# A change to a kernel

A Trainium2 kernel in raw Bass. Each change is traced through the code before it is run; then its result is given, and at the end why.

## The inputs

From the reference program:

~~~python
D_MODEL = 1024
BATCH = 1
SEQ = 512
DEPTH = 2
N_MIXERS = 2
HEAD_DIM = 64
SWA_Q_HEADS = D_MODEL // HEAD_DIM
SWA_KV_HEADS = SWA_Q_HEADS // 4
SWA_GROUP = SWA_Q_HEADS // SWA_KV_HEADS
SWA_WINDOW = 128
FOX_HEADS = D_MODEL // HEAD_DIM
BLOCK = 128
ROPE_THETA = 500000.0
ROT_DIM = HEAD_DIM // 4
N_EXPERTS = 16
N_GROUPS = 4
EXPERTS_PER_GROUP = N_EXPERTS // N_GROUPS
TOP_K = 2
D_EXPERT = D_MODEL // 4
ALPHA = (2.0 * DEPTH) ** 0.25
BETA = (8.0 * DEPTH) ** -0.25
LN_EPS = 1e-5
NEG = -1e30
N_SWA_LAYERS = (DEPTH + 1) // 2
N_FOX_LAYERS = DEPTH // 2
SWA_IN = (SWA_Q_HEADS + 2 * SWA_KV_HEADS) * HEAD_DIM
FOX_IN = 3 * FOX_HEADS * HEAD_DIM + FOX_HEADS
kernel_name = "hybrid_swa_sink_fox_deepnorm_group_moe"
_drawn_inputs = setup_inputs
def setup_inputs(seed: int = 0) -> dict:
    key = jax.random.key(seed)
    ks = jax.random.split(key, 20)
    f32 = jnp.float32
    nrm = lambda k, shape, s: jax.random.normal(k, shape, f32) * s
    qk_cols_swa = (SWA_Q_HEADS + SWA_KV_HEADS) * HEAD_DIM
    v_cols_swa = SWA_KV_HEADS * HEAD_DIM
    swa_w_in = jnp.concatenate([
        nrm(ks[1], (N_SWA_LAYERS, D_MODEL, qk_cols_swa), D_MODEL ** -0.5),
        nrm(ks[2], (N_SWA_LAYERS, D_MODEL, v_cols_swa), D_MODEL ** -0.5 * BETA)], axis=-1)
    fox_hd = FOX_HEADS * HEAD_DIM
    fox_w_in = jnp.concatenate([
        nrm(ks[5], (N_FOX_LAYERS, D_MODEL, 2 * fox_hd), D_MODEL ** -0.5),
        nrm(ks[6], (N_FOX_LAYERS, D_MODEL, fox_hd), D_MODEL ** -0.5 * BETA),
        nrm(ks[7], (N_FOX_LAYERS, D_MODEL, FOX_HEADS), 0.5 * D_MODEL ** -0.5)], axis=-1)
    return {
        "x": jax.random.normal(ks[0], (BATCH, SEQ, D_MODEL), f32),
        "ln_gain": 1.0 + nrm(ks[3], (DEPTH, 2, D_MODEL), 0.02),
        "ln_bias": nrm(ks[4], (DEPTH, 2, D_MODEL), 0.02),
        "swa_w_in": swa_w_in,
        "swa_sinks": nrm(ks[8], (N_SWA_LAYERS, SWA_Q_HEADS), 0.5),
        "swa_w_o": nrm(ks[9], (N_SWA_LAYERS, SWA_Q_HEADS * HEAD_DIM, D_MODEL), (SWA_Q_HEADS * HEAD_DIM) ** -0.5 * BETA),
        "fox_w_in": fox_w_in,
        "fox_b_f": jax.random.uniform(ks[10], (N_FOX_LAYERS, FOX_HEADS), f32, 1.0, 6.0),
        "fox_w_o": nrm(ks[11], (N_FOX_LAYERS, fox_hd, D_MODEL), fox_hd ** -0.5 * BETA),
        "w_router": nrm(ks[12], (D_MODEL, N_EXPERTS), D_MODEL ** -0.5),
        "b_router": nrm(ks[13], (N_EXPERTS,), 0.01),
        "w_gate": nrm(ks[14], (DEPTH, N_EXPERTS, D_MODEL, D_EXPERT), D_MODEL ** -0.5),
        "w_up": nrm(ks[15], (DEPTH, N_EXPERTS, D_MODEL, D_EXPERT), D_MODEL ** -0.5),
        "w_down": nrm(ks[16], (DEPTH, N_EXPERTS, D_EXPERT, D_MODEL), D_EXPERT ** -0.5 * BETA),
    }
def setup_inputs(seed=0):
    import zlib
    import numpy as np
    out = dict(_drawn_inputs(seed))
    spreads = {}
    factors = {'swa_sinks': 7.719}
    for name, (base, spread) in spreads.items():
        noise = np.random.default_rng([zlib.crc32(name.encode()), seed]).standard_normal(out[name].shape)
        drawn = base * np.exp(spread * noise) if base else spread * noise
        out[name] = __import__('jax').numpy.asarray(drawn.astype(out[name].dtype))
    for name, factor in factors.items():
        out[name] = (out[name] * factor).astype(out[name].dtype)
    return out
~~~

## The kernel

This version passes the check below. Parts that the changes do not touch are left out, as marked.

~~~python
import concourse.bass as bass
from concourse import mybir
from contextlib import ExitStack
P = 128
SEQ, D = 512, 1024
HD = 64
NH = D // HD
NKV = NH // 4
WINDOW = 128
NT = SEQ // P
KC = D // P
BLK = 512
NE, NG, TOPK = 16, 4, 2
EPG = NE // NG
F = D // 4
FC = F // P
ROT = HD // 4
DEPTH = 2
ALPHA = (2.0 * DEPTH) ** 0.25
LN_EPS = 1e-5
SCALE = HD ** -0.5
NEG = -1e30
CAP = 96
OVF = (SEQ * TOPK - 1) // CAP
SLOTS = (NE + OVF) * CAP
PAIRS = NH // 2
UNITS = NH * NT
RING = 4
SLOT_WORDS = KC * BLK + FC * D
IN_BLOCKS = (3, 6)
OUT_BLOCKS = 2
IN_USE = (0, IN_BLOCKS[0] + OUT_BLOCKS + NE)
OUT_USE = tuple(IN_USE[l] + IN_BLOCKS[l] for l in range(DEPTH))
IN_ORDER = ((0, 1, 2), (4, 5, 0, 1, 2, 3))
EXP_USE = tuple(OUT_USE[l] + OUT_BLOCKS for l in range(DEPTH))
def trunk(nc, x, ln_gain, ln_bias, swa_w_in, swa_sinks, swa_w_o, fox_w_in, fox_b_f, fox_w_o,
          w_router, b_router, w_gate, w_up, w_down, rope, out):
    fp32, fp32r, bf16, i32, u32 = mybir.dt.float32, mybir.dt.float32r, mybir.dt.bfloat16, mybir.dt.int32, mybir.dt.uint32
    ALU = mybir.AluOpType
    ACT = mybir.ActivationFunctionType
    X = mybir.AxisListType.X
    ctx = ExitStack()
    with ctx:
        def sb(name, shape, dt=fp32):
            return ctx.enter_context(nc.sbuf_tensor(name, shape, dt))
        base = -(-nc.sbuf_base // 32) * 32
        xres = sb("xres", [P, NT, D])
        xT = sb("xT", [P, KC, SEQ])
        ring = sb("ring", [P, RING, SLOT_WORDS])
        lnp = sb("lnp", [P, 2, D])
        ident = sb("ident", [P, P])
        before = sb("before", [P, P])
        ones = sb("ones", [P, P])
        before_b = sb("before_b", [P, P], bf16)
        ones_b = sb("ones_b", [P, P], bf16)
        asn_b = sb("asn_b", [P, NT * NE], bf16)
# ... lines 57 to 62 left out
        wf = sb("wf", [P, KC, NH])
# ... lines 64 to 74 left out
        pos = sb("pos", [P, NT, 2], u32)
        ovf_id = sb("ovf_id", [1, OVF + 1], i32)
        arena_at = -(-nc.sbuf_base // 32) * 32
        arena = sb("arena", [P, 15700])
        def area(at, n, pattern=None, **kw):
            a = arena[:, at:at + n]
            return a.rearrange(pattern, **kw) if pattern else a
        QT = area(0, PAIRS * SEQ, "p (h t) -> p h t", h=PAIRS)
        KT = area(4096, PAIRS * SEQ, "p (h t) -> p h t", h=PAIRS)
        V = area(8192, NT * D, "p (t n) -> p t n", t=NT)
# ... lines 85 to 87 left out
        tok = area(6144, 2 * BLK, "p (b n) -> p b n", b=2)
        V0 = area(7168, NT * F, "p (t n) -> p t n", t=NT)
        zeros = area(14352, D)
        cb = lnp[:, :, :].rearrange("p b (h n) -> p b h n", h=2)
        fz = area(12288, 4 * SEQ, "p (k n) -> p k n", k=4)
        def small(at, *shape):
            n = 1
            for s in shape:
                n *= s
            a = area(at, n)
            if len(shape) == 2:
                return a.rearrange("p (a b) -> p a b", a=shape[0])
            if len(shape) == 3:
                return a.rearrange("p (a b c) -> p a b c", a=shape[0], b=shape[1])
            return a
# ... lines 103 to 120 left out
        hsb = area(6656, 2 * F, "p (b n) -> p b n", b=2)
        hT = area(7168, 2 * FC * CAP, "p (b c n) -> p b c n", b=2, c=FC)
        ysb = area(7680, 2 * D, "p (b n) -> p b n", b=2)
        gy = area(9728, 4 * D, "p (b k n) -> p b k n", b=2, k=2)
        xT_at = base + 4 * NT * D
        ring_at = xT_at + 4 * KC * SEQ
        attn_high = nc.alloc_sbuf_tensor_at("attn_high", [P, KC, SEQ], fp32r, offset=xT_at)
        attn_low = nc.alloc_sbuf_tensor_at("attn_low", [P, KC, SEQ], fp32r, offset=arena_at)
        def behind_block(name, slot, shape):
            return nc.alloc_sbuf_tensor_at(name, shape, fp32r, offset=ring_at + 4 * (slot * SLOT_WORDS + KC * BLK))
        xlow = nc.alloc_sbuf_tensor_at("xlow", [P, KC, SEQ], fp32r, offset=xT_at)
        xhigh = [behind_block(f"xhigh{i}", 2 + i, [P, KC // 2, SEQ]) for i in range(2)]
        x0_high = nc.alloc_sbuf_tensor_at("x0_high", [P, KC, SEQ], fp32r, offset=arena_at + 4 * 8192)
        halves = [behind_block(f"high{i}", i, [P, KC // 2, BLK]) for i in range(RING)]
        lows = [nc.alloc_sbuf_tensor_at(f"low{i}", [P, KC, BLK], fp32r, offset=ring_at + 4 * i * SLOT_WORDS) for i in range(RING)]
        def split(use, pair, c):
            return slot_in(use)[:, c, :], halves[2 * pair + c // 4][:, c % 4, :], lows[use % RING][:, c, :]
        wsplit = [behind_block(f"wsplit{i}", i, [P, 2, KC, P]) for i in range(2)]
        bank = [ctx.enter_context(nc.psum_tensor(f"bank{i}", [P, 512], fp32)) for i in range(8)]
        xs = nc.dram_tensor("xs", [SLOTS, D], fp32).ap()
        ys = nc.dram_tensor("ys", [SLOTS, D], fp32).ap()
        cd = nc.dram_tensor("cd", [NH, SEQ], fp32).ap()
# ... lines 143 to 145 left out
        def S(name):
            if name not in sems:
                sems[name] = ctx.enter_context(nc.semaphore(name))
            return sems[name]
        def chain(eng, name):
            n = [0]
            def link(ins):
                n[0] += 1
                ins.then_inc(S(name), 1)
                eng.wait_ge(S(name), n[0])
            return link
        def slot_in(k):
            return ring[:, k % RING, 0:KC * BLK].rearrange("p (c n) -> p c n", c=KC)
        def slot_down(k):
            return ring[:, k % RING, KC * BLK:SLOT_WORDS].rearrange("p (c n) -> p c n", c=FC)
        def weights_here(eng, k, more=0):
            eng.wait_ge(S(f"w_loaded{k % RING}"), ring_count(k) + more)
        def n_dmas(k):
            return 3 if any(EXP_USE[l] <= k < EXP_USE[l] + NE for l in range(DEPTH)) else 1
        def ring_count(k):
            return 16 * sum(n_dmas(j) for j in range(k % RING, k + 1, RING))
        OV_STEPS = 11
        UNIT = [(hp, n, half) for hp in range(PAIRS) for n in (3, 0, 2, 1) for half in range(2)]
        GROUPS = (IN_BLOCKS[0] * NT, 4 * 4 + 2 * NT)
        def s_bank(u):
            return bank[(0, 1, 2, 7)[u % 4]]
        block = ctx.enter_context(nc.Block())
        @block.sync
        def _(eng):
            def load_x(t):
                eng.dma_start(xres[:, t, :], x[0, t * P:(t + 1) * P, :]).then_inc(S(f"x_in{t}"), 16)
            load_x(0)
            def wait_used(k):
                l = 0 if k < IN_USE[1] else 1
                if k < OUT_USE[l]:
                    j = k - IN_USE[l]
                    eng.wait_ge(S(f"proj_done{l}"), 4 * (j + 1) if l == 0 else max(2 * NT, 4 * (j + 1)))
                elif k < EXP_USE[l]:
                    eng.wait_ge(S(f"wo_done{l}"), OUT_BLOCKS * (NT - 1) + k - OUT_USE[l] + 1)
                else:
                    eng.wait_ge(S(f"y_done{l}"), k - EXP_USE[l] + 1)
            def load_block(k, src):
                if k >= RING:
                    wait_used(k - RING)
                eng.dma_start(slot_in(k), src.rearrange("(c p) n -> p c n", p=P)).then_inc(S(f"w_loaded{k % RING}"), 16)
            def load_expert(s, w, e, sem):
                load_gate_up(s, w, e, sem)
                load_down(s, w, e, sem)
            def load_gate_up(s, w, e, sem):
                gu = slot_in(s)
                eng.dma_start(gu[:, :, 0:F], w_gate[w, e].rearrange("(c p) f -> p c f", p=P)).then_inc(sem, 16)
                eng.dma_start(gu[:, :, F:2 * F], w_up[w, e].rearrange("(c p) f -> p c f", p=P)).then_inc(sem, 16)
            def load_down(s, w, e, sem):
                eng.dma_start(slot_down(s), w_down[w, e].rearrange("(c p) n -> p c n", p=P)).then_inc(sem, 16)
# ... lines 200 to 250 left out
        def _(eng):
            link = chain(eng, "pool_step")
            link(eng.memset(ident[:, :], 0.0))
            eng.affine_select(out=ident[:, :], in_=ident[:, :], compare_op=ALU.not_equal, fill=1.0,
                              base=0, pattern=[[-1, P]], channel_multiplier=1).then_inc(S("ident"), 1)
            eng.wait_ge(S("ident"), 1)
            link(eng.memset(ones[:, :], 1.0))
            link(eng.affine_select(out=before[:, :], in_=ones[:, :], compare_op=ALU.is_ge, fill=0.0,
                                   base=-1, pattern=[[1, P]], channel_multiplier=-1))
            link(eng.memset(band[:, :, :], 0.0))
            link(eng.memset(causal_b[:, :], 0.0))
# ... lines 262 to 268 left out
            link(eng.iota(jo[:, :], [[1, OVF]], base=0, channel_multiplier=0, allow_small_or_imprecise_dtypes=True))
            link(eng.iota(places[:, :], [[1, CAP]], base=0, channel_multiplier=0, allow_small_or_imprecise_dtypes=True))
            link(eng.memset(mhalf[:, :], -0.5))
            link(eng.tensor_copy(before_b[:, :], before[:, :]))
            link(eng.tensor_copy(ones_b[:, :], ones[:, :]))
            link(eng.tensor_copy(ident_b[:, :], ident[:, :]))
            link(eng.tensor_copy(causal_b[:, SEQ - P:SEQ], band[:, 1, :]))
            eng.memset(zeros, 0.0).then_inc(S("consts"), 1)
# ... lines 277 to 284 left out
            def load_norm(l, w):
                eng.dma_start(lnp[:, 0, :], ln_gain[l, w].partition_broadcast(P)).then_inc(S("ln_in"), 16)
                eng.dma_start(lnp[:, 1, :], ln_bias[l, w].partition_broadcast(P)).then_inc(S("ln_in"), 16)
# ... lines 288 to 297 left out
            def load_bias(hp):
                eng.dma_start(cb[:, hp % 2, :, :], cd[2 * hp:2 * hp + 2].partition_broadcast(P)).then_inc(S(f"cb_in{hp % 2}"), 16)
# ... lines 300 to 332 left out
                def gather(t):
                    if t >= 2:
                        eng.wait_ge(S(f"mixed{l}"), t - 1)
                    for k in range(TOPK):
                        eng.indirect_dma_start(gy[:, t % 2, k, :], None, ys,
                                               bass.IndirectOffsetOnAxis(ap=pos[:, t, k:k + 1], axis=0)).then_inc(S(f"gy_in{l}{t % 2}"), 16)
# ... lines 339 to 342 left out
        def _(eng):
            def turn_x(t, a):
                if a == "in":
                    eng.wait_ge(S(f"x_in{t}"), 16)
                else:
                    eng.wait_ge(S(f"x_ready{a}"), t + 1)
                if t >= 1:
                    eng.wait_ge(S(f"xt_act{a}"), t)
                    eng.wait_ge(S(f"xt_dve{a}"), t)
                for c in range(KC):
                    mm = eng.transpose(bank[3 + c // 4][:, (c % 4) * P:(c % 4 + 1) * P],
                                       xres[:, t, c * P:(c + 1) * P], ident[:, :])
                mm.then_inc(S(f"xt_done{a}"), 1)
            eng.wait_ge(S("ident"), 1)
            turn_x(0, "in")
            for l in range(DEPTH):
                def xT_here(a, t):
                    eng.wait_ge(S(f"xt_act{a}"), t + 1)
                    eng.wait_ge(S(f"xt_dve{a}"), t + 1)
                def three(out, ah, al, wh, wl, c):
                    eng.matmul(out, ah, wh, start=(c == 0), stop=False)
                    eng.matmul(out, ah, wl, start=False, stop=False)
                    return eng.matmul(out, al, wh, start=False, stop=(c == KC - 1))
                def project(k, lhs, rhs, use):
                    if k >= 2:
                        eng.wait_ge(S(f"proj_free{l}{k % 2}"), k // 2)
                    weights_here(eng, use)
                    for c in range(KC):
                        mm = eng.matmul(bank[k % 2][:, :], lhs(c), rhs(c), start=(c == 0), stop=(c == KC - 1))
                    mm.then_inc(S(f"proj_done{l}"), 1)
                if l == 0:
                    def turn_heads(k):
                        eng.wait_ge(S("roped"), k + 1)
                        if k >= 2:
                            eng.wait_ge(S("qkT_free"), k - 1)
                        for i in range(4):
                            mm = eng.transpose(bank[5 + k % 2][:, i * P:(i + 1) * P], tok[:, k % 2, i * P:(i + 1) * P], ident[:, :])
                        mm.then_inc(S("qkT_done"), 1)
                    for j in range(IN_BLOCKS[0]):
                        for t in range(NT):
# ... lines 383 to 386 left out
                            for c in range(KC):
# ... lines 388 to 393 left out
                                mm = three(bank[k % 2][:, :], x0_high[:, c, cols], xlow[:, c, cols], wh, wl, c)
                            mm.then_inc(S(f"proj_done{l}"), 1)
                            if k >= 1:
                                turn_heads(k - 1)
                    turn_heads(GROUPS[0] - 1)
                    eng.wait_ge(S("qkT_free"), GROUPS[0])
                else:
                    turn_x(0, "01")
                    for t in range(NT):
                        xT_here("01", t)
                        for b in range(2):
                            if b == 1 and t + 1 < NT:
                                turn_x(t + 1, "01")
                            w = slot_in(IN_USE[1] + b)
                            project(2 * t + b, lambda c: xT[:, c, t * P:(t + 1) * P], lambda c: w[:, c, :], IN_USE[1] + b)
                        if t == 0:
                            eng.wait_ge(S("const_in"), 96)
                        for c in range(KC):
                            mm = eng.matmul(bank[7][0:NH, t * P:(t + 1) * P], wf[:, c, :], xT[:, c, t * P:(t + 1) * P],
                                            start=(c == 0), stop=(c == KC - 1))
                        mm.then_inc(S("forget"), 1)
                    eng.wait_ge(S("x_high"), NT)
                    eng.wait_ge(S("x_low"), NT)
                    for g in range(4 * 4):
                        k = 2 * NT + g
                        eng.wait_ge(S(f"proj_free{l}{k % 2}"), k // 2)
                        eng.wait_ge(S("w_high"), g + 1)
                        eng.wait_ge(S("w_low"), g + 1)
                        for c in range(KC):
                            xh, xl = xhigh[c // 4][:, c % 4, :], xlow[:, c, :]
                            wh, wl = wsplit[g % 2][:, 0, c, :], wsplit[g % 2][:, 1, c, :]
                            mm = three(bank[k % 2][:, :], wh, wl, xh, xl, c)
                        mm.then_inc(S(f"proj_done{l}"), 1)
                    for b in range(2):
                        eng.wait_ge(S(f"proj_free{l}{b}"), GROUPS[1] // 2)
                def keys(n):
                    return (max(n - 1, 0), n + 1) if l == 0 else (0, n + 1)
# ... lines 431 to 474 left out
                def route(t):
                    xT_here(f"{l}0", t)
                    if t == 0:
                        eng.wait_ge(S("const_in"), 96)
                    for c in range(KC):
                        mm = eng.matmul(bank[7][:, t * NE:(t + 1) * NE], xT[:, c, t * P:(t + 1) * P], wr[:, c, :],
                                        start=(c == 0), stop=(c == KC - 1))
                    mm.then_inc(S(f"logits{l}"), 1)
# ... lines 483 to 504 left out
                def turn_rows(b):
                    for c in range(KC):
                        mm = eng.transpose(bank[c // 4][:, (c % 4) * P:(c % 4) * P + CAP], xe[0:CAP, b, c * P:(c + 1) * P], ident[0:CAP, 0:CAP])
                    return mm
                def gate_up(b, use):
                    w = slot_in(use)
                    for c in range(KC):
                        mm = eng.matmul(bank[2 + b][0:CAP, :], xeT[:, b, c, :], w[:, c, :], start=(c == 0), stop=(c == KC - 1))
                    return mm
                def turn_h(b):
                    for c in range(FC):
                        mm = eng.transpose(bank[4][:, c * P:c * P + CAP], hsb[0:CAP, b, c * P:(c + 1) * P], ident[0:CAP, 0:CAP])
                    return mm
                def down(b, use):
                    w = slot_down(use)
                    for half in range(2):
                        for c in range(FC):
                            mm = eng.matmul(bank[5 + half][0:CAP, :], hT[:, b, c, :], w[:, c, half * BLK:(half + 1) * BLK],
                                            start=(c == 0), stop=(c == FC - 1))
                    return mm
# ... lines 525 to 539 left out
                def down_of(e, b, use, reused):
                    eng.wait_ge(S(f"hT_ready{l}"), e + 1)
                    if reused:
                        eng.wait_ge(S(f"y_act{l}"), e)
                        eng.wait_ge(S(f"y_dve{l}"), e)
                    down(b, use).then_inc(S(f"y_done{l}"), 1)
# ... lines 546 to 577 left out
        def _(eng):
            def evac_x(a, t):
                eng.wait_ge(S(f"xt_done{a}"), t + 1)
                eng.copy(xT[:, 0:4, t * P:(t + 1) * P], bank[3][:, :].rearrange("p (c n) -> p c n", c=4)).then_inc(S(f"xt_act{a}"), 1)
            def high_weights(g):
                use = IN_USE[1] + 2 + g // 4
                weights_here(eng, use)
                if g >= 2:
                    eng.wait_ge(S("proj_done1"), 2 * NT + g - 1)
                eng.copy(wsplit[g % 2][:, 0, :, :], slot_in(use)[:, :, (g % 4) * P:(g % 4 + 1) * P]).then_inc(S("w_high"), 1)
            def in_weights_high(p):
                j = p // KC
                w, high, _ = split(j, j % 2, p % KC)
                weights_here(eng, j)
                if j >= 2:
                    eng.wait_ge(S("proj_done0"), NT * (j - 1))
                eng.copy(high, w).then_inc(S("in_high"), 1)
            def x_high(t):
                eng.wait_ge(S("xt_donein"), t + 1)
                for half in range(2):
                    ins = eng.copy(x0_high[:, 4 * half:4 * half + 4, t * P:(t + 1) * P],
                                   bank[3 + half][:, :].rearrange("p (c n) -> p c n", c=4))
                ins.then_inc(S("xt_actin"), 1)
# ... lines 601 to 603 left out
            for l in range(DEPTH):
# ... lines 605 to 623 left out
                else:
                    eng.wait_ge(S("fz_abs"), 1)
                    eng.activation(fz[0:NH, 1, :], fz[0:NH, 1, :], ACT.Exp, scale=-1.0).then_inc(S("act_step"), 1)
                    eng.wait_ge(S("act_step"), 1)
                    eng.activation(fz[0:NH, 1, :], fz[0:NH, 1, :], ACT.Ln, bias=1.0).then_inc(S("fz_ln"), 1)
                    for g in range(4 * 4):
                        k = 2 * NT + g
                        if g % 2 == 0:
                            eng.wait_ge(S("proj_done1"), k + 1)
                            j, i = k // 4 - 2, k % 4
                            dst = QT[:, 4 * j + i, :] if j < 2 else KT[:, 4 * (j - 2) + i, :]
                            eng.copy(dst, bank[0][:, :]).then_inc(S("proj_free10"), 1)
                        if g + 2 < 4 * 4:
                            high_weights(g + 2)
                def expo(u):
                    hp, n, half = UNIT[u]
                    nk = P * (min(n, 1) + 1) + 1 if l == 0 else P * (n + 1)
                    eng.wait_ge(S(f"sp_ready{l}"), u + 1)
                    eng.activation(sp[:, u % 4, 0:nk], sp[:, u % 4, 0:nk], ACT.Exp, bias=nmax[:, u % 8:u % 8 + 1], scale=-1.0,
                                   accum_out=rsum[:, u % 8:u % 8 + 1]).then_inc(S(f"exp_done{l}"), 1)
                def out_weights_high(p):
                    w, high, _ = split(OUT_USE[l] + p // KC, p // KC, p % KC)
                    weights_here(eng, OUT_USE[l] + p // KC)
                    eng.copy(high, w).then_inc(S(f"out_high{l}"), 1)
                def out_high_part(k):
                    hp, n, _ = UNIT[2 * k]
                    eng.wait_ge(S(f"pv_done{l}"), 2 * k + 2)
                    eng.copy(attn_high[:, hp, n * P:(n + 1) * P], bank[5 + k % 2][:, 0:P]).then_inc(S(f"aT_high{l}"), 1)
# ... lines 652 to 674 left out
                def load_rows(e, b):
                    eng.dma_start(xe[0:CAP, b, :], xs_t[e]).then_inc(S(f"xe_in{l}{b}"), 16)
                def store_rows(e, b):
                    eng.wait_ge(S(f"y_dve{l}"), e + 1)
                    eng.wait_ge(S(f"y_act{l}"), e + 1)
                    eng.dma_start(ys_t[e], ysb[0:CAP, b, :]).then_inc(S(f"y_stored{l}{b}"), 16)
                def evac_rows(e, b):
                    eng.wait_ge(S(f"xeT_done{l}"), e + 1)
                    eng.copy(xeT[:, b, 0:4, :], bank[0][:, :].rearrange("p (c n) -> p c n", c=4)[:, :, 0:CAP]).then_inc(S(f"xeT_act{l}"), 1)
                def silu(e, b):
                    eng.wait_ge(S(f"gu_done{l}"), e + 1)
                    eng.activation(ssb[0:CAP, b, :], bank[2 + b][0:CAP, 0:F], ACT.Silu).then_inc(S(f"silu{l}"), 1)
                def evac_y(e, b, stored):
                    eng.wait_ge(S(f"y_done{l}"), e + 1)
                    if stored is not None:
                        eng.wait_ge(S(f"y_stored{l}{b}"), stored)
                    eng.copy(ysb[0:CAP, b, 0:BLK], bank[5][0:CAP, :]).then_inc(S(f"y_act{l}"), 1)
# ... lines 692 to 722 left out
                with eng.If(n_ovf > 0):
                    eng.wait_ge(S(f"y_stored{l}0"), 16 * NE // 2)
                    with eng.Fori(0, OVF) as j:
                        eng.wait_ge(S(f"ov_turn{l}"), OV_STEPS * (j + 1) + 1)
                        eng.copy(xeT[:, 0, 0:4, :], bank[0][:, :].rearrange("p (c n) -> p c n", c=4)[:, :, 0:CAP]).then_inc(S(f"ov_turn{l}"), 1)
                        eng.wait_ge(S(f"ov_turn{l}"), OV_STEPS * (j + 1) + 4)
                        eng.activation(ssb[0:CAP, 0, :], bank[2][0:CAP, 0:F], ACT.Silu).then_inc(S(f"ov_turn{l}"), 1)
                        eng.wait_ge(S(f"ov_turn{l}"), OV_STEPS * (j + 1) + 9)
                        eng.copy(ysb[0:CAP, 0, 0:BLK], bank[5][0:CAP, :]).then_inc(S(f"ov_turn{l}"), 1)
                def state_high(t):
                    evac_x(f"{l}1", t)
                    eng.wait_ge(S(f"xt_act{l}1"), t + 1)
                    eng.wait_ge(S(f"xt_dve{l}1"), t + 1)
                    for half in range(2):
                        ins = eng.copy(xhigh[half][:, :, t * P:(t + 1) * P], xT[:, 4 * half:4 * half + 4, t * P:(t + 1) * P])
                    ins.then_inc(S("x_high"), 1)
                if l + 1 < DEPTH:
                    state_high(0)
                    for t in range(NT):
                        if t == NT - 1:
                            high_weights(0)
                            high_weights(1)
                        for b in range(2):
                            eng.wait_ge(S("proj_done1"), 2 * t + b + 1)
                            eng.copy(V[:, t, b * BLK:(b + 1) * BLK], bank[b][:, :]).then_inc(S(f"proj_free1{b}"), 1)
                            if b == 0 and t + 1 < NT:
                                state_high(t + 1)
        @block.vector
        def _(eng):
            link = chain(eng, "dve_step")
            def evac_x_tile(a, t):
                eng.wait_ge(S(f"xt_done{a}"), t + 1)
                eng.tensor_copy(xT[:, 4:8, t * P:(t + 1) * P], bank[4][:, :].rearrange("p (c n) -> p c n", c=4)).then_inc(S(f"xt_dve{a}"), 1)
            def low_weights(g):
                use = IN_USE[1] + 2 + g // 4
                eng.wait_ge(S("w_high"), g + 1)
                if g >= 2:
                    eng.wait_ge(S("proj_done1"), 2 * NT + g - 1)
                weights_here(eng, use)
                eng.tensor_tensor(wsplit[g % 2][:, 1, :, :], slot_in(use)[:, :, (g % 4) * P:(g % 4 + 1) * P],
                                  wsplit[g % 2][:, 0, :, :], ALU.subtract).then_inc(S("w_low"), 1)
            norms = [0]
            def norm(l, w, t):
                v = xres[:, t, :]
                if t == 0:
                    norms[0] += 1
                    eng.wait_ge(S("ln_in"), 32 * norms[0])
                eng.bn_stats(stats[:, t, 0, :], xres[:, t, 0:BLK])
                link(eng.bn_stats(stats[:, t, 1, :], xres[:, t, BLK:D]))
                eng.bn_aggr(mv[:, t, :], stats[:, t, :, :].rearrange("p a b -> p (a b)")).then_inc(S(f"ln_stats{l}{w}"), 1)
                eng.wait_ge(S(f"ln_stats{l}{w}"), t + 1)
                link(eng.scalar_tensor_tensor(v, v, mv[:, t, 0:1], lnp[:, 0, :], ALU.subtract, ALU.mult))
                eng.wait_ge(S(f"rstd{l}{w}"), t + 1)
                eng.scalar_tensor_tensor(v, v, rstd[:, t:t + 1], lnp[:, 1, :], ALU.mult, ALU.add).then_inc(S(f"x_ready{l}{w}"), 1)
            def in_weights_low(p):
                w, high, low = split(p // KC, p // KC % 2, p % KC)
                eng.wait_ge(S("in_high"), p + 1)
                eng.tensor_tensor(low, w, high, ALU.subtract).then_inc(S("in_low"), 1)
            def x_low(t):
                eng.wait_ge(S("xt_actin"), t + 1)
                for half in range(2):
                    cols = slice(t * P, (t + 1) * P)
                    ins = eng.tensor_tensor(xlow[:, 4 * half:4 * half + 4, cols], bank[3 + half][:, :].rearrange("p (c n) -> p c n", c=4),
                                            x0_high[:, 4 * half:4 * half + 4, cols], ALU.subtract)
                ins.then_inc(S("xt_dvein"), 1)
# ... lines 788 to 792 left out
            for l in range(DEPTH):
                if l == 0:
                    def evac_heads(k):
                        eng.wait_ge(S("qkT_done"), k + 1)
                        j, t = k // NT, k % NT
                        dst = QT[:, 4 * j:4 * j + 4, :] if j < 2 else KT[:, 0:4, :]
                        eng.tensor_copy(dst[:, :, t * P:(t + 1) * P],
                                        bank[5 + k % 2][:, :].rearrange("p (h n) -> p h n", h=4)).then_inc(S("qkT_free"), 1)
# ... lines 801 to 828 left out
                            in_weights_low(KC * (j + 1) + 2 * t + 1)
                    evac_heads(GROUPS[0] - 1)
                else:
                    for t in range(NT):
                        if t == NT - 1:
                            low_weights(0)
                            low_weights(1)
                        eng.wait_ge(S("x_high"), t + 1)
                        eng.wait_ge(S("forget"), t + 1)
                        for half in range(2):
                            part = xT[:, 4 * half:4 * half + 4, t * P:(t + 1) * P]
                            ins = eng.tensor_tensor(xlow[:, 4 * half:4 * half + 4, t * P:(t + 1) * P], part,
                                                    xhigh[half][:, :, t * P:(t + 1) * P], ALU.subtract)
                        ins.then_inc(S("x_low"), 1)
                    z, az, ls, c = (fz[0:NH, k, :] for k in range(4))
                    link(eng.tensor_scalar(z, bank[7][0:NH, :], bf[:, 0:1], None, ALU.add))
                    link(eng.tensor_scalar(az, z, -1.0, None, ALU.mult))
# ... lines 846 to 851 left out
                    eng.tensor_scalar(c, c, -1.0 / SCALE, None, ALU.mult).then_inc(S("decay"), 1)
                    for g in range(4 * 4):
                        k = 2 * NT + g
                        if g % 2 == 1:
                            eng.wait_ge(S("proj_done1"), k + 1)
                            j, i = k // 4 - 2, k % 4
                            dst = QT[:, 4 * j + i, :] if j < 2 else KT[:, 4 * (j - 2) + i, :]
                            eng.tensor_copy(dst, bank[1][:, :]).then_inc(S("proj_free11"), 1)
                        if g + 2 < 4 * 4:
                            low_weights(g + 2)
                    eng.wait_ge(S("cd_out"), 16)
                def mask_and_max(u):
                    hp, n, half = UNIT[u]
                    h = 2 * hp + half
                    eng.wait_ge(S(f"s_done{l}"), u + 1)
                    if u >= 4:
                        eng.wait_ge(S(f"pT_done{l}"), u - 3)
                    s, o, m = s_bank(u), sp[:, u % 4, :], nmax[:, u % 8:u % 8 + 1]
                    if l == 0:
                        nk = P * (min(n, 1) + 1)
                        bias = band[:, :, :].rearrange("p a k -> p (a k)")[:, 2 * P - nk:2 * P]
                        eng.tensor_copy(o[:, nk:nk + 1], sink[:, h:h + 1])
                        eng.tensor_tensor_reduce(out=o[:, 0:nk], in0=s[:, 0:nk], in1=bias, scale=-SCALE,
                                                 scalar=sink[:, h:h + 1], op0=ALU.add, op1=ALU.min,
                                                 accum_out=m).then_inc(S("sp_ready0"), 1)
                    else:
                        if u % (2 * NT) == 0:
                            eng.wait_ge(S(f"cb_in{hp % 2}"), 16 * (hp // 2 + 1))
                        nk = P * (n + 1)
                        eng.tensor_tensor_reduce(out=o[:, 0:nk], in0=s[:, 0:nk], in1=cb[:, hp % 2, half, 0:nk],
                                                 scale=-SCALE, scalar=-NEG, op0=ALU.add, op1=ALU.min,
                                                 accum_out=m).then_inc(S("sp_ready1"), 1)
                def normalise(u):
                    hp, n, half = UNIT[u]
                    nk = P * (min(n, 1) + 1) if l == 0 else P * (n + 1)
                    eng.wait_ge(S(f"exp_done{l}"), u + 1)
                    link(eng.reciprocal(rinv[:, u % 8:u % 8 + 1], rsum[:, u % 8:u % 8 + 1]))
                    eng.tensor_scalar(sp[:, u % 4, 0:nk], sp[:, u % 4, 0:nk], rinv[:, u % 8:u % 8 + 1], None, ALU.mult).then_inc(S(f"p_ready{l}"), 1)
                def evac_out(k):
                    hp, n, _ = UNIT[2 * k]
                    eng.wait_ge(S(f"aT_high{l}"), k + 1)
                    eng.tensor_tensor(attn_low[:, hp, n * P:(n + 1) * P], bank[5 + k % 2][:, 0:P],
                                      attn_high[:, hp, n * P:(n + 1) * P], ALU.subtract).then_inc(S(f"aT_ready{l}"), 1)
# ... lines 895 to 927 left out
                def over(a, n):
                    return a.unsqueeze(2).to_broadcast([P, a.shape[1], n])
                def tiles(a):
                    return a.unsqueeze(1).to_broadcast([P, NT, a.shape[1]])
# ... lines 932 to 1004 left out
                def evac_rows(e, b):
                    eng.wait_ge(S(f"xeT_done{l}"), e + 1)
                    eng.tensor_copy(xeT[:, b, 4:8, :], bank[1][:, :].rearrange("p (c n) -> p c n", c=4)[:, :, 0:CAP]).then_inc(S(f"xeT_dve{l}"), 1)
                def evac_hT(e, b):
                    eng.wait_ge(S(f"hT_done{l}"), e + 1)
                    eng.tensor_copy(hT[:, b, :, :], bank[4][:, 0:F].rearrange("p (c n) -> p c n", c=FC)[:, :, 0:CAP]).then_inc(S(f"hT_ready{l}"), 1)
                def times_up(e, b):
                    eng.wait_ge(S(f"silu{l}"), e + 1)
                    eng.tensor_tensor(hsb[0:CAP, b, :], ssb[0:CAP, b, :], bank[2 + b][0:CAP, F:2 * F], ALU.mult).then_inc(S(f"h_ready{l}"), 1)
                def evac_y(e, b, stored):
                    eng.wait_ge(S(f"y_done{l}"), e + 1)
                    if stored is not None:
                        eng.wait_ge(S(f"y_stored{l}{b}"), stored)
                    eng.tensor_copy(ysb[0:CAP, b, BLK:D], bank[6][0:CAP, :]).then_inc(S(f"y_dve{l}"), 1)
# ... lines 1019 to 1048 left out
                        eng.tensor_copy(hT[:, 0, :, :], bank[4][:, 0:F].rearrange("p (c n) -> p c n", c=FC)[:, :, 0:CAP]).then_inc(S(f"ov_turn{l}"), 1)
                        eng.wait_ge(S(f"ov_turn{l}"), OV_STEPS * (j + 1) + 9)
                        eng.tensor_copy(ysb[0:CAP, 0, BLK:D], bank[6][0:CAP, :]).then_inc(S(f"ov_turn{l}"), 1)
                for t in range(NT):
                    eng.wait_ge(S(f"gy_in{l}{t % 2}"), 32 * (t // 2 + 1))
                    if t == 0:
                        eng.wait_ge(S(f"scaled{l}"), NT)
                    v = xres[:, t, :]
                    link(eng.scalar_tensor_tensor(v, gy[:, t % 2, 0, :], gates[:, t, 0:1], v, ALU.mult, ALU.add))
                    if l + 1 < DEPTH and t >= 1:
                        evac_x_tile(f"{l}1", t - 1)
                    eng.scalar_tensor_tensor(v, gy[:, t % 2, 1, :], gates[:, t, 1:2], v, ALU.mult, ALU.add).then_inc(S(f"mixed{l}"), 1)
                    eng.wait_ge(S(f"mixed{l}"), t + 1)
                    norm(l, 1, t)
                if l + 1 < DEPTH:
                    evac_x_tile(f"{l}1", NT - 1)
_INS = ["x", "ln_gain", "ln_bias", "swa_w_in", "swa_sinks", "swa_w_o", "fox_w_in", "fox_b_f", "fox_w_o",
        "w_router", "b_router", "w_gate", "w_up", "w_down"]
def kernel(**inputs):
    import numpy as np
    import concourse.bacc as bacc
    from concourse.bass_utils import run_bass_kernel_spmd
    half = ROT // 2
    inv_freq = np.power(np.float32(500000.0), -np.arange(half, dtype=np.float32) * np.float32(2.0 / ROT)).astype(np.float32)
    ang = np.arange(SEQ, dtype=np.float32)[:, None] * inv_freq[None, :]
    rope = np.stack([np.tile(np.cos(ang), 2), np.tile(np.sin(ang), 2)], axis=1).astype(np.float32)
    nc = bacc.Bacc("TRN2", target_bir_lowering=False, num_devices=1)
    arrays, args = {}, []
    for name in _INS:
        a = np.ascontiguousarray(inputs[name])
        arrays[f"in_{name}"] = a
        args.append(nc.dram_tensor(f"in_{name}", a.shape, mybir.dt.from_np(a.dtype), kind="ExternalInput").ap())
    arrays["rope"] = rope
    args.append(nc.dram_tensor("rope", rope.shape, mybir.dt.float32, kind="ExternalInput").ap())
    args.append(nc.dram_tensor("out", (1, SEQ, D), mybir.dt.float32, kind="ExternalOutput").ap())
    trunk(nc, *args)
    r = run_bass_kernel_spmd(nc, [arrays], core_ids=[0])
    return r.results[0]["out"]
~~~

## The check

Each version is built for the chip and then run in the instruction-level simulator with its race detector on. The run must end, and the outputs must be finite and agree with the reference within bounds. A version can fail by a data race, a semaphore race, a deadlock, NaN or inf, wrong values, a read of memory that it has not written, or a refusal by the build. The simulator fills memory that was never written with NaN and refuses most reads of bytes that still belong to an earlier tile.

## Change 1, to the kernel above

~~~diff
--- before.py
+++ after.py
@@ -49,8 +49,6 @@
         ring = sb("ring", [P, RING, SLOT_WORDS])
         lnp = sb("lnp", [P, 2, D])
         ident = sb("ident", [P, P])
-        before = sb("before", [P, P])
-        ones = sb("ones", [P, P])
         before_b = sb("before_b", [P, P], bf16)
         ones_b = sb("ones_b", [P, P], bf16)
         asn_b = sb("asn_b", [P, NT * NE], bf16)
@@ -75,7 +73,7 @@
         pos = sb("pos", [P, NT, 2], u32)
         ovf_id = sb("ovf_id", [1, OVF + 1], i32)
         arena_at = -(-nc.sbuf_base // 32) * 32
-        arena = sb("arena", [P, 15700])
+        arena = sb("arena", [P, 12288 + KC * SEQ + 2 * KC * NH])
         def area(at, n, pattern=None, **kw):
             a = arena[:, at:at + n]
             return a.rearrange(pattern, **kw) if pattern else a
@@ -88,8 +86,9 @@
         tok = area(6144, 2 * BLK, "p (b n) -> p b n", b=2)
         V0 = area(7168, NT * F, "p (t n) -> p t n", t=NT)
         zeros = area(14352, D)
+        ones, before = area(14352, P), area(14352 + P, P)
         cb = lnp[:, :, :].rearrange("p b (h n) -> p b h n", h=2)
-        fz = area(12288, 4 * SEQ, "p (k n) -> p k n", k=4)
+        fz = area(4096, 4 * SEQ, "p (k n) -> p k n", k=4)
         def small(at, *shape):
             n = 1
             for s in shape:
@@ -121,7 +120,7 @@
         hsb = area(6656, 2 * F, "p (b n) -> p b n", b=2)
         hT = area(7168, 2 * FC * CAP, "p (b c n) -> p b c n", b=2, c=FC)
         ysb = area(7680, 2 * D, "p (b n) -> p b n", b=2)
-        gy = area(9728, 4 * D, "p (b k n) -> p b k n", b=2, k=2)
+        gy = area(0, 4 * D, "p (b k n) -> p b k n", b=2, k=2)
         xT_at = base + 4 * NT * D
         ring_at = xT_at + 4 * KC * SEQ
         attn_high = nc.alloc_sbuf_tensor_at("attn_high", [P, KC, SEQ], fp32r, offset=xT_at)
@@ -129,7 +128,8 @@
         def behind_block(name, slot, shape):
             return nc.alloc_sbuf_tensor_at(name, shape, fp32r, offset=ring_at + 4 * (slot * SLOT_WORDS + KC * BLK))
         xlow = nc.alloc_sbuf_tensor_at("xlow", [P, KC, SEQ], fp32r, offset=xT_at)
-        xhigh = [behind_block(f"xhigh{i}", 2 + i, [P, KC // 2, SEQ]) for i in range(2)]
+        x1_high = nc.alloc_sbuf_tensor_at("x1_high", [P, KC, SEQ], fp32r, offset=arena_at + 4 * 12288)
+        wf_parts = nc.alloc_sbuf_tensor_at("wf_parts", [P, 2, KC, NH], fp32r, offset=arena_at + 4 * (12288 + KC * SEQ))
         x0_high = nc.alloc_sbuf_tensor_at("x0_high", [P, KC, SEQ], fp32r, offset=arena_at + 4 * 8192)
         halves = [behind_block(f"high{i}", i, [P, KC // 2, BLK]) for i in range(RING)]
         lows = [nc.alloc_sbuf_tensor_at(f"low{i}", [P, KC, BLK], fp32r, offset=ring_at + 4 * i * SLOT_WORDS) for i in range(RING)]
@@ -165,7 +165,7 @@
         def ring_count(k):
             return 16 * sum(n_dmas(j) for j in range(k % RING, k + 1, RING))
         OV_STEPS = 11
-        UNIT = [(hp, n, half) for hp in range(PAIRS) for n in (3, 0, 2, 1) for half in range(2)]
+        UNIT = [(hp, n, half) for hp in range(PAIRS) for n in (0, 3, 1, 2) for half in range(2)]
         GROUPS = (IN_BLOCKS[0] * NT, 4 * 4 + 2 * NT)
         def s_bank(u):
             return bank[(0, 1, 2, 7)[u % 4]]
@@ -254,8 +254,8 @@
             eng.affine_select(out=ident[:, :], in_=ident[:, :], compare_op=ALU.not_equal, fill=1.0,
                               base=0, pattern=[[-1, P]], channel_multiplier=1).then_inc(S("ident"), 1)
             eng.wait_ge(S("ident"), 1)
-            link(eng.memset(ones[:, :], 1.0))
-            link(eng.affine_select(out=before[:, :], in_=ones[:, :], compare_op=ALU.is_ge, fill=0.0,
+            link(eng.memset(ones, 1.0))
+            link(eng.affine_select(out=before, in_=ones, compare_op=ALU.is_ge, fill=0.0,
                                    base=-1, pattern=[[1, P]], channel_multiplier=-1))
             link(eng.memset(band[:, :, :], 0.0))
             link(eng.memset(causal_b[:, :], 0.0))
@@ -269,8 +269,8 @@
             link(eng.iota(jo[:, :], [[1, OVF]], base=0, channel_multiplier=0, allow_small_or_imprecise_dtypes=True))
             link(eng.iota(places[:, :], [[1, CAP]], base=0, channel_multiplier=0, allow_small_or_imprecise_dtypes=True))
             link(eng.memset(mhalf[:, :], -0.5))
-            link(eng.tensor_copy(before_b[:, :], before[:, :]))
-            link(eng.tensor_copy(ones_b[:, :], ones[:, :]))
+            link(eng.tensor_copy(before_b[:, :], before))
+            link(eng.tensor_copy(ones_b[:, :], ones))
             link(eng.tensor_copy(ident_b[:, :], ident[:, :]))
             link(eng.tensor_copy(causal_b[:, SEQ - P:SEQ], band[:, 1, :]))
             eng.memset(zeros, 0.0).then_inc(S("consts"), 1)
@@ -363,13 +363,6 @@
                     eng.matmul(out, ah, wh, start=(c == 0), stop=False)
                     eng.matmul(out, ah, wl, start=False, stop=False)
                     return eng.matmul(out, al, wh, start=False, stop=(c == KC - 1))
-                def project(k, lhs, rhs, use):
-                    if k >= 2:
-                        eng.wait_ge(S(f"proj_free{l}{k % 2}"), k // 2)
-                    weights_here(eng, use)
-                    for c in range(KC):
-                        mm = eng.matmul(bank[k % 2][:, :], lhs(c), rhs(c), start=(c == 0), stop=(c == KC - 1))
-                    mm.then_inc(S(f"proj_done{l}"), 1)
                 if l == 0:
                     def turn_heads(k):
                         eng.wait_ge(S("roped"), k + 1)
@@ -401,26 +394,30 @@
                     turn_x(0, "01")
                     for t in range(NT):
                         xT_here("01", t)
+                        cols = slice(t * P, (t + 1) * P)
                         for b in range(2):
+                            k = 2 * t + b
                             if b == 1 and t + 1 < NT:
                                 turn_x(t + 1, "01")
-                            w = slot_in(IN_USE[1] + b)
-                            project(2 * t + b, lambda c: xT[:, c, t * P:(t + 1) * P], lambda c: w[:, c, :], IN_USE[1] + b)
-                        if t == 0:
-                            eng.wait_ge(S("const_in"), 96)
-                        for c in range(KC):
-                            mm = eng.matmul(bank[7][0:NH, t * P:(t + 1) * P], wf[:, c, :], xT[:, c, t * P:(t + 1) * P],
-                                            start=(c == 0), stop=(c == KC - 1))
-                        mm.then_inc(S("forget"), 1)
-                    eng.wait_ge(S("x_high"), NT)
-                    eng.wait_ge(S("x_low"), NT)
+                            if t == 0:
+                                eng.wait_ge(S("v_low"), KC * (b + 1))
+                            else:
+                                eng.wait_ge(S(f"proj_free{l}{b}"), t)
+                            for c in range(KC):
+                                _, wh, wl = split(IN_USE[1] + b, b, c)
+                                mm = three(bank[b][:, :], x1_high[:, c, cols], xlow[:, c, cols], wh, wl, c)
+                            mm.then_inc(S(f"proj_done{l}"), 1)
+                    eng.wait_ge(S("wf_low"), 1)
+                    for c in range(KC):
+                        mm = three(bank[7][0:NH, :], wf_parts[:, 0, c, :], wf_parts[:, 1, c, :], x1_high[:, c, :], xlow[:, c, :], c)
+                    mm.then_inc(S("forget"), 1)
                     for g in range(4 * 4):
                         k = 2 * NT + g
                         eng.wait_ge(S(f"proj_free{l}{k % 2}"), k // 2)
                         eng.wait_ge(S("w_high"), g + 1)
                         eng.wait_ge(S("w_low"), g + 1)
                         for c in range(KC):
-                            xh, xl = xhigh[c // 4][:, c % 4, :], xlow[:, c, :]
+                            xh, xl = x1_high[:, c, :], xlow[:, c, :]
                             wh, wl = wsplit[g % 2][:, 0, c, :], wsplit[g % 2][:, 1, c, :]
                             mm = three(bank[k % 2][:, :], wh, wl, xh, xl, c)
                         mm.then_inc(S(f"proj_done{l}"), 1)
@@ -582,8 +579,7 @@
             def high_weights(g):
                 use = IN_USE[1] + 2 + g // 4
                 weights_here(eng, use)
-                if g >= 2:
-                    eng.wait_ge(S("proj_done1"), 2 * NT + g - 1)
+                eng.wait_ge(S("proj_done1"), 2 * NT + g - 1 if g >= 2 else 2 * NT - 1)
                 eng.copy(wsplit[g % 2][:, 0, :, :], slot_in(use)[:, :, (g % 4) * P:(g % 4 + 1) * P]).then_inc(S("w_high"), 1)
             def in_weights_high(p):
                 j = p // KC
@@ -628,6 +624,8 @@
                     eng.activation(fz[0:NH, 1, :], fz[0:NH, 1, :], ACT.Ln, bias=1.0).then_inc(S("fz_ln"), 1)
                     for g in range(4 * 4):
                         k = 2 * NT + g
+                        if g == 2 * 4:
+                            eng.wait_ge(S("cd_out"), 16)
                         if g % 2 == 0:
                             eng.wait_ge(S("proj_done1"), k + 1)
                             j, i = k // 4 - 2, k % 4
@@ -730,23 +728,27 @@
                         eng.wait_ge(S(f"ov_turn{l}"), OV_STEPS * (j + 1) + 9)
                         eng.copy(ysb[0:CAP, 0, 0:BLK], bank[5][0:CAP, :]).then_inc(S(f"ov_turn{l}"), 1)
                 def state_high(t):
-                    evac_x(f"{l}1", t)
-                    eng.wait_ge(S(f"xt_act{l}1"), t + 1)
-                    eng.wait_ge(S(f"xt_dve{l}1"), t + 1)
+                    eng.wait_ge(S(f"xt_done{l}1"), t + 1)
                     for half in range(2):
-                        ins = eng.copy(xhigh[half][:, :, t * P:(t + 1) * P], xT[:, 4 * half:4 * half + 4, t * P:(t + 1) * P])
-                    ins.then_inc(S("x_high"), 1)
+                        ins = eng.copy(x1_high[:, 4 * half:4 * half + 4, t * P:(t + 1) * P],
+                                       bank[3 + half][:, :].rearrange("p (c n) -> p c n", c=4))
+                    ins.then_inc(S(f"xt_act{l}1"), 1)
                 if l + 1 < DEPTH:
+                    for p in range(2 * KC):
+                        w, high, _ = split(IN_USE[1] + p // KC, p // KC, p % KC)
+                        weights_here(eng, IN_USE[1] + p // KC)
+                        eng.copy(high, w).then_inc(S("v_high"), 1)
+                    eng.copy(wf_parts[:, 0, :, :], wf[:, :, :]).then_inc(S("v_high"), 1)
                     state_high(0)
                     for t in range(NT):
-                        if t == NT - 1:
-                            high_weights(0)
-                            high_weights(1)
                         for b in range(2):
                             eng.wait_ge(S("proj_done1"), 2 * t + b + 1)
                             eng.copy(V[:, t, b * BLK:(b + 1) * BLK], bank[b][:, :]).then_inc(S(f"proj_free1{b}"), 1)
                             if b == 0 and t + 1 < NT:
                                 state_high(t + 1)
+                            if b == 0 and t == NT - 1:
+                                high_weights(0)
+                                high_weights(1)
         @block.vector
         def _(eng):
             link = chain(eng, "dve_step")
@@ -829,17 +831,9 @@
                             in_weights_low(KC * (j + 1) + 2 * t + 1)
                     evac_heads(GROUPS[0] - 1)
                 else:
-                    for t in range(NT):
-                        if t == NT - 1:
-                            low_weights(0)
-                            low_weights(1)
-                        eng.wait_ge(S("x_high"), t + 1)
-                        eng.wait_ge(S("forget"), t + 1)
-                        for half in range(2):
-                            part = xT[:, 4 * half:4 * half + 4, t * P:(t + 1) * P]
-                            ins = eng.tensor_tensor(xlow[:, 4 * half:4 * half + 4, t * P:(t + 1) * P], part,
-                                                    xhigh[half][:, :, t * P:(t + 1) * P], ALU.subtract)
-                        ins.then_inc(S("x_low"), 1)
+                    low_weights(0)
+                    low_weights(1)
+                    eng.wait_ge(S("forget"), 1)
                     z, az, ls, c = (fz[0:NH, k, :] for k in range(4))
                     link(eng.tensor_scalar(z, bank[7][0:NH, :], bf[:, 0:1], None, ALU.add))
                     link(eng.tensor_scalar(az, z, -1.0, None, ALU.mult))
@@ -852,6 +846,8 @@
                     eng.tensor_scalar(c, c, -1.0 / SCALE, None, ALU.mult).then_inc(S("decay"), 1)
                     for g in range(4 * 4):
                         k = 2 * NT + g
+                        if g == 2 * 4 + 1:
+                            eng.wait_ge(S("cd_out"), 16)
                         if g % 2 == 1:
                             eng.wait_ge(S("proj_done1"), k + 1)
                             j, i = k // 4 - 2, k % 4
@@ -859,7 +855,6 @@
                             eng.tensor_copy(dst, bank[1][:, :]).then_inc(S("proj_free11"), 1)
                         if g + 2 < 4 * 4:
                             low_weights(g + 2)
-                    eng.wait_ge(S("cd_out"), 16)
                 def mask_and_max(u):
                     hp, n, half = UNIT[u]
                     h = 2 * hp + half
@@ -1049,6 +1044,20 @@
                         eng.tensor_copy(hT[:, 0, :, :], bank[4][:, 0:F].rearrange("p (c n) -> p c n", c=FC)[:, :, 0:CAP]).then_inc(S(f"ov_turn{l}"), 1)
                         eng.wait_ge(S(f"ov_turn{l}"), OV_STEPS * (j + 1) + 9)
                         eng.tensor_copy(ysb[0:CAP, 0, BLK:D], bank[6][0:CAP, :]).then_inc(S(f"ov_turn{l}"), 1)
+                if l + 1 < DEPTH:
+                    for p in range(2 * KC):
+                        w, high, low = split(IN_USE[1] + p // KC, p // KC, p % KC)
+                        eng.wait_ge(S("v_high"), p + 1)
+                        eng.tensor_tensor(low, w, high, ALU.subtract).then_inc(S("v_low"), 1)
+                    eng.wait_ge(S("v_high"), 2 * KC + 1)
+                    eng.tensor_tensor(wf_parts[:, 1, :, :], wf[:, :, :], wf_parts[:, 0, :, :], ALU.subtract).then_inc(S("wf_low"), 1)
+                def state_low(t):
+                    eng.wait_ge(S(f"xt_act{l}1"), t + 1)
+                    for half in range(2):
+                        cols = slice(t * P, (t + 1) * P)
+                        ins = eng.tensor_tensor(xlow[:, 4 * half:4 * half + 4, cols], bank[3 + half][:, :].rearrange("p (c n) -> p c n", c=4),
+                                                x1_high[:, 4 * half:4 * half + 4, cols], ALU.subtract)
+                    ins.then_inc(S(f"xt_dve{l}1"), 1)
                 for t in range(NT):
                     eng.wait_ge(S(f"gy_in{l}{t % 2}"), 32 * (t // 2 + 1))
                     if t == 0:
@@ -1056,12 +1065,12 @@
                     v = xres[:, t, :]
                     link(eng.scalar_tensor_tensor(v, gy[:, t % 2, 0, :], gates[:, t, 0:1], v, ALU.mult, ALU.add))
                     if l + 1 < DEPTH and t >= 1:
-                        evac_x_tile(f"{l}1", t - 1)
+                        state_low(t - 1)
                     eng.scalar_tensor_tensor(v, gy[:, t % 2, 1, :], gates[:, t, 1:2], v, ALU.mult, ALU.add).then_inc(S(f"mixed{l}"), 1)
                     eng.wait_ge(S(f"mixed{l}"), t + 1)
                     norm(l, 1, t)
                 if l + 1 < DEPTH:
-                    evac_x_tile(f"{l}1", NT - 1)
+                    state_low(NT - 1)
 _INS = ["x", "ln_gain", "ln_bias", "swa_w_in", "swa_sinks", "swa_w_o", "fox_w_in", "fox_b_f", "fox_w_o",
         "w_router", "b_router", "w_gate", "w_up", "w_down"]
 def kernel(**inputs):
~~~

### Trace

**Step 1. Hunks in order.**
- `ones` and `before` leave their own tensors for arena words 14352 to 14608, inside `zeros`.
- The arena grows from 15700 to 12288+4096+256 = 16640 words.
- `fz` moves from 12288 to 4096, and `gy` from 9728 to 0.
- `xhigh` goes. `x1_high` takes arena words 12288 to 16384, and `wf_parts` 16384 to 16640.
- `UNIT` token order becomes (0,3,1,2).
- PE: the V projection and the forget product become three-product fp32r sums, waiting on `v_low`, `proj_free1b` and `wf_low`. `forget` is raised once, and the `const_in`, `x_high` and `x_low` waits go.
- Scalar: `high_weights` waits for 7 when g<2. A `cd_out` wait comes at g=8. `state_high` reads banks 3 and 4. The V block and `wf` highs raise `v_high`.
- Vector: lows of V and `wf`, `state_low`, `low_weights(0)` and `(1)` moved, `cd_out` wait at g=9.

**Step 2. Space.** Printed tensors: xres 4096, xT 4096, ring 4·6144 = 24576, lnp 2048, ident 128, arena 16640, wf 128 words, making 51712 words = 206848 bytes. The three printed bf16 tensors add 640, and pos 32, giving 207520. Band, causal_b, ident_b and wr, at their likely shapes, add 2816: 210336. The Trainium skill gives about 208 KiB = 212992 usable. Net growth is 940−256 = 684 words = 2736 bytes. Some declarations are left out, so the sum cannot be completed; the named small ones (places, stats, mv, rstd, sinks) are hundreds of bytes. A small risk remains.

**Step 3. `ones` and `before` inside `zeros`.** The Pool memset, `affine_select` and both copies are all wrapped in `link`, which waits on each completion. `eng.memset(zeros, 0.0)` follows them. The bf16 copies are thus taken before the overwrite. `x0_high` ends at 12288, so it does not touch them.

**Step 4. V weight split.** IN_USE[1] = 3+2+16 = 21, so the V blocks are uses 21 and 22 in slots 1 and 2. Highs of 21 go to `halves[0]`, `halves[1]`, behind slots 0 and 1; highs of 22 go behind slots 2 and 3. Could they overwrite down weights still in use? Expert uses 17 to 20 own slots 1, 2, 3, 0. Scalar's `evac_y` for e=15 waits for `y_done0` at 16, and in the overflow branch its last step waits for `down`. The loop comes behind both. `weights_here(eng, 21)` and `(…, 22)` cover the source. Vector's low is written in place after `v_high >= p+1`. PE waits for 8 at b=0 and 16 at b=1, exactly KC per block.

**Step 5. `wf` without `const_in`.** Is scalar's read of `wf` ordered after its load? PE waits `const_in` 96 in `route(0)` of layer 0, before any expert, and scalar waits `gu_done0` raised later by PE. The order is transitive. Vector reads it after `v_high >= 17`. Both halves of `wf_parts` are written before `wf_low`.

**Step 6. The state pipeline.** t=0: PE `turn_x(0,"01")` waits `x_ready01` 1. Scalar copies banks 3 and 4, raising `xt_act01`; vector then subtracts from the same banks, raising `xt_dve01`. These accesses are serial, so no bank is shared at once. PE's next turn waits for both at t. `state_low(0)` sits in vector iteration 1, and needs only norm 0. `state_high(1)` needs `proj_done1` 1, which needs `state_low(0)` and `v_low` 8, then turn 1, which needs norm 1. Vector iteration 2 reaches `state_low(1)` after norm 1. The last trip, `state_low(3)`, follows norm 3. No cycle appears.

**Step 7. Bank counts.** For t=1..3, `proj_free1b >= t` matches t earlier V copies. At g=0, k=8 needs `proj_free10` 4; k=9 needs `proj_free11` 4; k=10 needs 5, after scalar's g=0 copy. At t=0, banks 0 and 1 were last read in row evacuation, before `v_high` and `v_low` on those engines. Closed.

**Step 8. `wsplit` over `halves[0]`, `[1]`.** The last b=0 product is k=6, count 7 = 2·NT−1, which `high_weights(0)` and `(1)` now await. Vector follows through `w_high`. Use 25 reloads slot 1 only at `proj_done1` 8, and use 26 reloads slot 2 at 8, when both lows are finished.

**Step 9. Forget.** Arguments put wf high and low as stationary `[128,16]` and `x1_high`, `xlow` as moving `[128,512]`. Output is 16×512, one bank; `start` appears only at c=0's first matmul. `xT_here("01",3)` covers all tokens. Vector waits for 1, the new single increment. It runs `low_weights(0)` and `(1)` first; these need scalar after count 7, so PE is not blocked.

**Step 10. `fz` under KT.** KT begins at 4096, first written at g=8 by scalar and g=9 by vector. Both now wait `cd_out` 16. Vector raises `decay` before its loop, and scalar's Ln precedes its loop. The store's issue line is left out; reaching g=8 needs nothing from KT. QT writes at g<8 stay under 4096.

**Step 11. `gy` at 0 to 4096.** It may share bytes with expert rows; gathering depends on stored `ys`, which follows their last reads, though those waits are partly left out. QT writes come after count 9, hence after `state_low(3)` and all gy reads. V at 8192 and above no longer meets gy.

**Step 12. `x1_high` against other arena users.** Moving `gy` and `fz` clears their printed overlaps. Layer 1 probabilities are written after `s_done1`, and PE first waits for `proj_free1b` = 12, so the projections have finished. `zeros` is overlaid; its DMA uses and the small areas are left out. `xlow` replaces xT only after routing.

**Step 13. `UNIT`.** `expo`, `normalise`, `mask_and_max`, `out_high_part` and `evac_out` all take n from the table, two halves adjacent. `attn_low[hp, n]` overlays exactly the QT columns already consumed by that unit's scores. Hidden score and `wo` lines might fix an order; they cannot be judged.

**Step 14. Weighing.** No printed line gives a fault. The riskiest access is `wsplit` over V highs, closed by `2 * NT - 1`, with KT over `fz` next, closed by `cd_out`. The residue is tight space, hidden arena users and hidden order assumptions. A pass is forecast.

Verdict before the run: it passes the check (chance of passing: 80 in 100).

### Result

The version passed the check.

## Why change 1 passed

A near version read memory that it had not written, or went out of bounds:

~~~text
RuntimeError: Attempt to read data for psum tensor bank7 (id: 8) accessed memory that's partially uninitialized
~~~

From that version to this one:

~~~diff
--- before.py
+++ after.py
@@ -834,4 +834,5 @@
                     low_weights(0)
                     low_weights(1)
+                    eng.wait_ge(S("forget"), 1)
                     z, az, ls, c = (fz[0:NH, k, :] for k in range(4))
                     link(eng.tensor_scalar(z, bank[7][0:NH, :], bf[:, 0:1], None, ALU.add))
~~~

The place that the near version breaks is vector's read of the forget product. Change 1 turned four per-tile products into one 16×512 product in bank 7, raised by a single `mm.then_inc(S("forget"), 1)` after all eight V products. Apart from its own wait for `forget`, vector now reaches `link(eng.tensor_scalar(z, bank[7][0:NH, :], bf[:, 0:1], None, ALU.add))` straight from `low_weights(0)` and `low_weights(1)`. Those wait for `w_high`, and of PE's products `high_weights` waits only for `proj_done1` at 2·4−1 = 7, before the eighth V product and the forget product. Only `eng.wait_ge(S("forget"), 1)` orders the read after the write.

The near version differs by exactly that line, and its message names `bank7` as partially uninitialized. The message does not name the instruction, but the `tensor_scalar` is the likely reader. Partly is likely because printed layer 0 uses fill few columns: scores are read to 256 and logits take 64, while this read spans 512. The score writes themselves are left out.

The deciding rule comes from the code and a skill page: engines run in parallel and only semaphores order them. The check on unwritten memory comes from the message. On a chip the missing wait could yield stale values or a bank collision; not run.

The trace in hindsight. The forecast was right. Step 9 decided it: it pairs PE's single `forget` increment with vector's wait for 1, and notes that `low_weights(0)` and `(1)` need scalar only "after count 7". The near run shows that this wait was necessary. Step 14 ranked the `wsplit` and KT accesses higher; no run tests those waits alone.

Step 2 rested on likely shapes; the pass settles that the space fits. Steps 10 to 13 rested partly on left-out lines, for the decay store, row waits, arena users and score order; the pass shows no fault found there in the simulator, nothing about the chip.

To carry over. When several per-tile products with a counted wait become one product with one increment, check that the reader on another engine still waits for that increment, or that its preceding waits do not stop short of the product.
